# A change to a kernel

A Trainium2 kernel in raw Bass. Each change is traced through the code before it is run; then its result is given, and at the end why.

## The inputs

From the reference program:

~~~python
D_MODEL = 1024
BATCH = 1
SEQ = 256
DEPTH = 2
CHUNK = 64
Q_BLOCK = 128
HEAD_DIM = 64
A_HEADS = 8
A_KV_HEADS = 2
A_WINDOW = 128
A_WINDOW_CHUNKS = A_WINDOW // CHUNK
B_HEADS = 8
FORGET_BIAS_INIT = 2.0
C_HEADS = D_MODEL // (2 * HEAD_DIM)
A_Q = A_HEADS * HEAD_DIM
A_KV = A_KV_HEADS * HEAD_DIM
B_W = B_HEADS * HEAD_DIM
EVEN_IN = A_Q + 2 * A_KV + 3 * B_W + B_HEADS
EVEN_MIX = A_Q + B_W
C_QK = 2 * C_HEADS * HEAD_DIM
C_V = C_HEADS * 2 * HEAD_DIM
ODD_IN = 2 * C_QK + C_V
D_FF = 2816
N_EXPERTS = 8
TOP_K = 2
D_FF_EXPERT = 3584
MOE_BLOCK = 256
N_EVEN = (DEPTH + 1) // 2
N_ODD = DEPTH // 2
ALPHA = (2.0 * DEPTH) ** 0.25
BETA = (8.0 * DEPTH) ** -0.25
LN_EPS = 1e-5
RMS_EPS = 1e-5
NEG_INF = -1e30
kernel_name = "hybrid_swa_fox_diffattn_moe_deepnorm"
_drawn_inputs = setup_inputs
def setup_inputs(seed: int = 0) -> dict:
    key = jax.random.key(seed)
    ks = iter(jax.random.split(key, 32))
    def nrm(shape, scale):
        return scale * jax.random.normal(next(ks), shape, jnp.float32)
    D = D_MODEL
    return {
        "x": nrm((BATCH, SEQ, D), 1.0),
        "e_w_in": nrm((N_EVEN, D, EVEN_IN), D ** -0.5),
        "e_b_forget": FORGET_BIAS_INIT + nrm((N_EVEN, B_HEADS), 0.1),
        "e_sinks": nrm((N_EVEN, A_HEADS), 0.5),
        "e_w_out": nrm((N_EVEN, EVEN_MIX, D), BETA * EVEN_MIX ** -0.5),
        "e_ln1_g": 1.0 + nrm((N_EVEN, D), 0.02),
        "e_ln1_b": nrm((N_EVEN, D), 0.02),
        "e_w_gate": nrm((N_EVEN, D, D_FF), D ** -0.5),
        "e_w_up": nrm((N_EVEN, D, D_FF), D ** -0.5),
        "e_w_down": nrm((N_EVEN, D_FF, D), BETA * D_FF ** -0.5),
        "e_ln2_g": 1.0 + nrm((N_EVEN, D), 0.02),
        "e_ln2_b": nrm((N_EVEN, D), 0.02),
        "o_w_in": nrm((N_ODD, D, ODD_IN), D ** -0.5),
        "o_lambda_q1": nrm((N_ODD, HEAD_DIM), 0.1),
        "o_lambda_k1": nrm((N_ODD, HEAD_DIM), 0.1),
        "o_lambda_q2": nrm((N_ODD, HEAD_DIM), 0.1),
        "o_lambda_k2": nrm((N_ODD, HEAD_DIM), 0.1),
        "o_subln_g": 1.0 + nrm((N_ODD, 2 * HEAD_DIM), 0.02),
        "o_w_out": nrm((N_ODD, C_V, D), BETA * C_V ** -0.5),
        "o_ln1_g": 1.0 + nrm((N_ODD, D), 0.02),
        "o_ln1_b": nrm((N_ODD, D), 0.02),
        "o_w_router": nrm((N_ODD, D, N_EXPERTS), D ** -0.5),
        "o_w_gate": nrm((N_ODD, N_EXPERTS, D, D_FF_EXPERT), D ** -0.5),
        "o_w_up": nrm((N_ODD, N_EXPERTS, D, D_FF_EXPERT), D ** -0.5),
        "o_w_down": nrm((N_ODD, N_EXPERTS, D_FF_EXPERT, D), BETA * D_FF_EXPERT ** -0.5),
        "o_ln2_g": 1.0 + nrm((N_ODD, D), 0.02),
        "o_ln2_b": nrm((N_ODD, D), 0.02),
    }
def setup_inputs(seed=0):
    import zlib
    import numpy as np
    out = dict(_drawn_inputs(seed))
    spreads = {}
    factors = {'e_b_forget': 64.0,
     'e_sinks': 8.0,
     'o_lambda_q1': 3.264,
     'o_lambda_k1': 5.007,
     'o_lambda_q2': 3.233,
     'o_lambda_k2': 4.407,
     'o_subln_g': 7.521,
     'o_ln2_g': 7.793,
     'o_ln2_b': 7.844}
    for name, (base, spread) in spreads.items():
        noise = np.random.default_rng([zlib.crc32(name.encode()), seed]).standard_normal(out[name].shape)
        drawn = base * np.exp(spread * noise) if base else spread * noise
        out[name] = __import__('jax').numpy.asarray(drawn.astype(out[name].dtype))
    for name, factor in factors.items():
        out[name] = (out[name] * factor).astype(out[name].dtype)
    return out
~~~

## The kernel

This version passes the check below. Parts that the changes do not touch are left out, as marked.

~~~python
from contextlib import ExitStack
import numpy as np
import concourse.bass as bass
from concourse import mybir
ALU = mybir.AluOpType
ACT = mybir.ActivationFunctionType
AX_X = mybir.AxisListType.X
F32 = mybir.dt.float32
F32R = mybir.dt.float32r
I32 = mybir.dt.int32
P = 128
D = 1024
TOK = 256
TB = TOK // P
# ... lines 15 to 21 left out
D_FFE = 3584
# ... lines 23 to 28 left out
EC = D_FFE // 512
# ... lines 30 to 35 left out
PER_EXP = 6 * EC
SPLIT_AHEAD = 3
N_MOE = N_EXP * PER_EXP
# ... lines 39 to 41 left out
assert N_DENSE % DENSE_SLOTS == 0 and PER_EXP % SLOTS == 0
assert N_DENSE % SPLIT_AHEAD == 0 and PER_EXP % SPLIT_AHEAD == 0
FFN_ORDER = []
for _c in range(FC):
    FFN_ORDER += [("gate", _c), ("up", _c)] + ([("down", _c - 1)] if _c else [])
FFN_ORDER.append(("down", FC - 1))
# ... lines 48 to 56 stand in the diff
GROUPS = [("A", 0, 0), ("A", 1, 0), ("B", 0, 0), ("B", 1, 0),
          ("C", 0, 0), ("C", 1, 0), ("C", 0, 1), ("C", 1, 1)]
TR_BEFORE = [0]
for _kind, _qblk, _map in GROUPS:
    TR_BEFORE.append(TR_BEFORE[-1] + (2 * (_qblk + 1) if _kind != "C" or _map == 1 else 0))
# ... lines 62 to 64 left out
def hidden_after(what, c):
    if what == "up" and c in (0, FC - 1):
        return c
    if what == "down" and c + 1 < FC - 1:
# ... lines 69 to 74 left out
        return k % DENSE_SLOTS, k // DENSE_SLOTS + 1
    return moe_slot(k - N_DENSE)
def moe_slot(m):
    s = (m + DENSE_SLOTS) % SLOTS
# ... lines 79 to 85 stand in the diff
    with ExitStack() as ctx:
        def sb(name, shape, dt=F32):
            return ctx.enter_context(nc.sbuf_tensor(name, shape, dt))
        def sem(name):
            return ctx.enter_context(nc.semaphore(name))
# ... lines 91 to 94 left out
        acc = sb("acc", [P, TB, D])
        xt = sb("xt", [P, KT, 2, TOK], F32R)
        xth, xtl = xt[:, :, 0, :], xt[:, :, 1, :]
        hth = sb("hth", [P, 512], F32R)
        htl = sb("htl", [P, 512], F32R)
        htmp = sb("htmp", [P, 512])
# ... lines 101 to 103 left out
        ohot_t = sb("ohot_t", [P, TOK], F32R)
# ... lines 105 to 123 left out
        cum_rows = nc.dram_tensor("cum_rows", (8, TOK), F32, kind="Internal").ap()
# ... lines 125 to 129 left out
        x_rows = nc.dram_tensor("x_rows", (TOK, D), F32, kind="Internal").ap()
        extra = raw[:, DENSE_SLOTS * UNIT:]
        qa = extra[:, 0:1024].rearrange("p (b t) -> p b t", t=TOK)
        ka = extra[:, 1024:1536].rearrange("p (b t) -> p b t", t=TOK)
        qb = extra[:, 1536:2560].rearrange("p (b t) -> p b t", t=TOK)
        kb = extra[:, 2560:3584].rearrange("p (b t) -> p b t", t=TOK)
        ve = extra[:, 3584:4864].rearrange("p (t n) -> p t n", t=TB)
        fz = extra[:, 5376:5520].rearrange("p (i n) -> p i n", n=16)
        qo = extra[:, 0:2048].rearrange("p (b t) -> p b t", t=TOK)
        ko = extra[:, 2048:4096].rearrange("p (b t) -> p b t", t=TOK)
        vo = extra[:, 4096:6144].rearrange("p (t n) -> p t n", t=TB)
        S = [extra[:, 6144 + 2048 * i:8192 + 2048 * i].rearrange("p (h n) -> p h n", h=8) for i in range(2)]
        spare = biasb[:, :, :].rearrange("p h n -> p (h n)")
        xg = spare[:, 2048:3072]
# ... lines 144 to 146 left out
        def hidden(c):
            if c < FC - 1:
                return [t[:, :].rearrange("p (k n) -> p k n", k=2) for t in (hth, htl)]
            return xth[:, 0:2, :], xtl[:, 0:2, :]
        cum_t = biasb[0:8, 0, 0:TOK]
# ... lines 152 to 155 left out
        gate_sum = htmp[:, :].rearrange("p (k n) -> p k n", k=2)
        up_sum = work[:, 256:768].rearrange("p (k n) -> p k n", k=2)
        picked = [spare[:, D * i:D * i + D] for i in range(3)] + [y]
        xo = raw[:, (LAST_SLOT + 1) * UNIT:(LAST_SLOT + 2) * UNIT].rearrange("p (t n) -> p t n", t=TB)
        bias = work[:, 0:B_END]
        xt_plain = [spare[:, 2048 - D * tb:3072 - D * tb].rearrange("p (k n) -> p k n", k=KT) for tb in range(TB)]
        lam_in = extra[:, 5520:5712].rearrange("p (i n) -> p i n", n=DH)
        lam_in2 = biasb[:, 0, 0:DH]
        ohot = work[:, 1024:1280].rearrange("p (t s) -> p t s", t=TB)
# ... lines 165 to 177 stand in the diff
            return ps[5 + nn][:, :].rearrange("p (k n) -> p k n", k=4)
        rt = [spare[:, 16 * i:16 * i + 16].rearrange("p (t n) -> p t n", t=TB) for i in range(16)]
        r1 = [spare[:, 256 + 2 * i:258 + 2 * i] for i in range(9)]
        ident = con[:, C_ID:C_ID + 128]
# ... lines 182 to 185 left out
        ps = [ctx.enter_context(nc.psum_tensor(f"ps{i}", [P, 512], F32)) for i in range(8)]
# ... lines 187 to 257 left out
        g0_ps = sem("first_gather_parts_in_psum")
        g0_hi = sem("first_gather_parts_hi_ready")
        flag_rdy = sem("flag_ready")
        m_silu = sem("expert_silu")
        m_h = sem("expert_hidden")
# ... lines 263 to 268 stand in the diff
        pick_in = sem("picked_rows_in")
        zeros_rdy = sem("zeros_ready")
        slots_zero = sem("x_slots_zeroed")
        x_to_rdy = sem("x_slot_rows_known")
        x_put = sem("x_put_to_slots")
# ... lines 274 to 328 left out
        def _(sp):
# ... lines 330 to 334 left out
            sp.dma_start(x[:, 1, :], x_in[0, P:TOK, :]).then_inc(x_here[1], 16)
# ... lines 336 to 354 left out
            with sp.Fori(0, N_EXP - 1) as e:
                for j in range(PER_EXP):
# ... lines 357 to 359 left out
                    sp.wait_ge(lo_rdy, e * PER_EXP + (N_DENSE + j + 1))
                    load(w_moe[e * PER_EXP + (SLOTS + j)], moe_slot(SLOTS + j)[0])
            for m in range(SLOTS + (N_EXP - 1) * PER_EXP, N_MOE):
                if m == SLOTS + (N_EXP - 1) * PER_EXP + 4:
# ... lines 364 to 375 left out
            with sp.If(more > 0):
# ... lines 377 to 379 left out
                with sp.Fori(N_EXP, 2 * N_EXP - 1) as e:
                    for j in range(PER_EXP):
                        sp.wait_ge(lo_rdy, e * PER_EXP + (N_DENSE + j + 1))
                        load(w_moe[(e - N_EXP) * PER_EXP + (SLOTS + j)], moe_slot(SLOTS + j)[0])
                for m in range(SLOTS + (N_EXP - 1) * PER_EXP, N_PASS1):
# ... lines 385 to 391 left out
        def _(pool):
            pool.wait_ge(q0_hi, 1)
            pool.tensor_tensor(wlo[:, 0, 0:UNIT // 4], raw[:, 0:UNIT // 4], whi[:, 0, 0:UNIT // 4].bitcast(F32),
                               ALU.subtract).then_inc(q0_lo, 1)
# ... lines 396 to 416 left out
            def gather_rows(n):
                pool.wait_ge(ix_rdy, n - (N_EXP - 1))
                pool.wait_ge(ga_ps, n)
                pool.indirect_dma_start(out=xg, out_offset=None, in_=x_rows[:, :],
                                        in_offset=bass.IndirectOffsetOnAxis(ap=slot_tok[:, 0:1], axis=0),
                                        bounds_check=TOK - 1, oob_is_err=False).then_inc(ga_in, 16)
# ... lines 423 to 425 left out
            for tb in range(TB):
                pool.wait_ge(src_rdy, 7 + tb)
                pool.tensor_copy(acc[:, tb, :].rearrange("p (q k r) -> p q k r", q=4, k=KT),
# ... lines 429 to 431 left out
            for i in range(2 * TB):
                pool.indirect_dma_start(out=x_slots[:, :],
                                        out_offset=bass.IndirectOffsetOnAxis(ap=x_to[:, i:i + 1], axis=0),
                                        in_=acc[:, i // 2, :], in_offset=None,
                                        bounds_check=N_EXP * P - 1, oob_is_err=False).then_inc(x_put, 16)
            pool.wait_ge(x_put, 16 * 2 * TB)
            for n in range(1, N_EXP):
                pool.wait_ge(ga_ps, n)
                for q in range(4):
# ... lines 441 to 446 stand in the diff
            for i in range(2 * TB):
                pool.indirect_dma_start(out=picked[i], out_offset=None, in_=y_rows[:, :],
                                        in_offset=bass.IndirectOffsetOnAxis(ap=pick_row[:, i:i + 1], axis=0),
                                        bounds_check=N_EXP * P - 1, oob_is_err=False).then_inc(pick_in, 16)
# ... lines 451 to 463 left out
        def _(pe):
# ... lines 465 to 472 left out
            def turn(t, tiles=range(4), wait=True):
                src = acc if t in (1, 4) else x
# ... lines 475 to 498 left out
            def to_rows(k, bank, t=None, blocks=range(2)):
                h, l = as_cols(whi, k), as_cols(wlo, k)
                for b in blocks:
                    for kt in range(KT):
# ... lines 503 to 505 left out
                        r = three(ps[bank][:, b * TOK:(b + 1) * TOK], h[:, kt, c], l[:, kt, c],
                                  xth[:, kt, :], xtl[:, kt, :], kt == 0, kt == KT - 1)
                return r
            def to_rows_wide(k, bank, t=None):
                h, l = as_cols(whi, k), as_cols(wlo, k)
                for b in range(2):
                    for kt in range(KT):
# ... lines 513 to 516 left out
                        r = mm(ps[bank + b][:, 0:TOK], l[:, kt, c], xth[:, kt, :], start=False, stop=kt == KT - 1)
# ... lines 518 to 530 left out
            def to_cols(k, bank, n, blocks=range(TB)):
                h, l = as_cols(whi, k), as_cols(wlo, k)
                for tb in blocks:
                    for kt in range(KT):
# ... lines 535 to 539 left out
                        r = three(ps[bank][:, tb * 256:tb * 256 + n], xth[:, kt, t], xtl[:, kt, t],
                                  h[:, kt, 0:n], l[:, kt, 0:n], kt == 0, kt == KT - 1)
                return r
            def to_halves(k, second, seen, i):
                h, l = as_half(whi, k), as_half(wlo, k)
                for tb in range(TB):
# ... lines 546 to 548 left out
                    for n in range(4):
                        kt = 4 * second + n
                        r = three(ps[4 + tb][:, :], xth[:, kt, t], xtl[:, kt, t], h[:, n, :], l[:, n, :],
# ... lines 552 to 603 left out
            def cumulate():
# ... lines 605 to 608 left out
                o = ps[7][0:8, 0:TOK]
                mm(o[:, 0:P], logf[:, 0, :], tri, start=True, stop=True)
                mm(o[:, P:TOK], logf[:, 0, :], ones, start=True, stop=False)
                mm(o[:, P:TOK], logf[:, 1, :], tri, start=False, stop=True).then_inc(cum_ps, 1)
# ... lines 613 to 713 left out
            def down(c, tb, k):
# ... lines 715 to 727 left out
            for i, (what, c) in enumerate(FFN_ORDER):
# ... lines 729 to 742 left out
                else:
                    if c:
                        pe.wait_ge(f_gate if what == "gate" else f_up, c)
# ... lines 746 to 822 left out
            def scatter(n, tb):
# ... lines 824 to 826 left out
                for nn in range(2):
# ... lines 828 to 831 left out
                    mm(bank[:, :], ohot_t[:, tb * P:(tb + 1) * P], out_half(xth, nn), start=True, stop=False)
                    mm(bank[:, :], ohot_t[:, tb * P:(tb + 1) * P], out_half(xtl, nn),
                       start=False, stop=True).then_inc(sc_ps, 1)
            def scatter_last(n, nn):
# ... lines 836 to 843 left out
                for tb in range(TB):
                    mm(ps[TAIL_BANKS[2 * nn + tb]][:, :], ohot_t[:, tb * P:(tb + 1) * P], out_half(xth, nn),
# ... lines 846 to 848 left out
                for tb in range(TB):
                    mm(ps[TAIL_BANKS[2 * nn + tb]][:, :], ohot_t[:, tb * P:(tb + 1) * P], out_half(xtl, nn),
                       start=False, stop=True).then_inc(tail_ps, 1)
            def expert(e, last=False, again=False):
                def hidden_t(c):
                    pe.wait_ge(m_h, e * EC + (c + 1))
                    if c == 0 and again:
                        pe.wait_ge(sc_acc, e * 4 - (4 * N_EXP - 4))
                    for i in range(4):
                        r = pe.transpose(ps[4][:, i * P:(i + 1) * P], htmp[:, i * P:(i + 1) * P], ident)
                    r.then_inc(m_tr, 1)
                def down(c, half, j, r2, n):
                    hh, hl = expert_hidden(c, 2 * half + r2)
                    cc = slice(n * 512, n * 512 + 512)
                    return three(ps[5 + n][:, :], hh, hl, as_rows(whi, j)[:, r2, cc], as_rows(wlo, j)[:, r2, cc],
                                 c == 0 and half == 0 and r2 == 0, c == EC - 1 and half == 1 and r2 == 1)
                for j, (what, c, half) in enumerate(EXP_ORDER):
# ... lines 866 to 870 left out
                    pe.wait_ge(lo_rdy, e * PER_EXP + (N_DENSE + j + 1))
                    if what == "down":
                        if half == 0:
                            pe.wait_ge(m_lo, e * EC + (c + 1))
                        if c == 0 and half == 0:
                            pe.wait_ge(ye_rdy, e * 2 + 1)
                        if last and j == PER_EXP - 2:
                            for r2 in range(2):
                                r = down(c, 0, j, r2, 0)
                        elif last and j == PER_EXP - 1:
                            for r2 in range(2):
                                r = down(c, 1, j, r2, 0)
                            r.then_inc(y_half, 1)
                            for r2 in range(2):
                                r = down(c, 0, j - 1, r2, 1)
                            scatter_last(N_EXP, 0)
                            for r2 in range(2):
                                r = down(c, 1, j, r2, 1)
                        else:
                            for i in range(4):
                                r = down(c, half, j, i // 2, i % 2)
                    else:
                        bank = ps[(0 if what == "gate" else 2) + c % 2]
                        h, l = as_half(whi, j), as_half(wlo, j)
                        for i in range(4):
                            kt = 4 * half + i
                            r = three(bank[:, :], xth[:, kt, 0:P], xtl[:, kt, 0:P], h[:, i, :], l[:, i, :],
                                      kt == 0, kt == KT - 1)
                    r.then_inc(w_used, 1)
                    if j == 1 and again:
                        scatter(e, 0)
                    if j == 3 and again:
                        scatter(e, 1)
                    if j == 5 and (last or again):
                        if again:
                            pe.wait_ge(sc_acc, e * 4 - (4 * N_EXP - 3))
                        else:
                            pe.wait_ge(oh_rdy, 2)
                        for tb in range(TB):
                            r = pe.transpose(ps[7][:, tb * P:(tb + 1) * P], ohot[:, tb, :], ident)
                        r.then_inc(oht_ps, 1)
# ... lines 912 to 920 stand in the diff
            first_gather()
            with pe.Fori(0, N_EXP - 1) as e:
                expert(e)
            expert(N_EXP - 1, True)
# ... lines 925 to 927 left out
            with pe.If(more > 0):
# ... lines 929 to 931 left out
                with pe.Fori(N_EXP, 2 * N_EXP) as e:
                    expert(e, again=True)
# ... lines 934 to 938 left out
        def _(act):
            A = act.activation
            def hi(wait, used, j, slot):
# ... lines 942 to 944 left out
                A(unit(whi, j), raw[:, slot * UNIT:(slot + 1) * UNIT], ACT.Copy).then_inc(hi_rdy, 1)
# ... lines 946 to 951 left out
            def turned(t, tiles=range(4)):
                for i in tiles:
                    tb, half, bank = tile_of(t, i)
                    act.wait_ge(xt_ps, 4 * t + i + 1)
                    A(xt_plain[tb][:, 4 * half:4 * half + 4, :] if t == 5 else
                      xth[:, 4 * half:4 * half + 4, tb * P:(tb + 1) * P],
                      ps[bank][:, :].rearrange("p (k n) -> p k n", k=4), ACT.Copy,
# ... lines 959 to 966 left out
            def norm_root(n, tb):
                st = stats[:, tb, :]
                act.wait_ge(mean_rdy, 2 * n + tb + 1)
                link(A(spare[:, 1024:2048], acc[:, tb, :], ACT.Square, bias=st[:, 3:4], accum_out=st[:, 4:5]))
# ... lines 971 to 991 left out
            def probs_out(g):
# ... lines 993 to 997 left out
                for half in range(2):
                    for kt in range(GROUPS[g][1] + 1):
# ... lines 1000 to 1002 left out
                        A(PT[g][:, kt, half * 512:(half + 1) * 512], ps[prob_banks(g)[n % 2]][:, :],
                          ACT.Copy).then_inc(pt_ev, 1)
# ... lines 1005 to 1019 left out
            def evac_values(o, i, pair):
                for tb in range(TB):
# ... lines 1022 to 1025 left out
                    A(o[:, tb, :], ps[4 + tb][:, :], ACT.Copy).then_inc(in_ev, 1)
            def evac_even(i):
# ... lines 1028 to 1033 left out
                if i == 0:
                    A(ve[:, :, 0:A_KV], b[:, :, 0:A_KV], ACT.Copy)
                    r = A(fz[:, 0, :].rearrange("p (t n) -> p t n", t=TB), b[:, :, A_KV:A_KV + 8], ACT.Copy)
                elif i < 3:
                    for s in range(2):
                        blk = 2 * (i - 1) + s
                        r = A(qa[:, blk, :], b[:, s, :], ACT.Copy, scale=con[:, C_QS + blk:C_QS + blk + 1])
                elif i == 3:
                    A(ka[:, 0, :], b[:, 0, :], ACT.Copy)
                    A(ka[0:64, 1, :], b[64:128, 0, :], ACT.Copy)
                    r = A(ka[64:128, 1, :], b[0:64, 0, :], ACT.Copy)
                elif i < 6:
                    r = A(qb[:, 2 * (i - 4):2 * (i - 4) + 2, :], b, ACT.Copy, scale=DH ** -0.5)
                else:
                    r = A(kb[:, 2 * (i - 6):2 * (i - 6) + 2, :], b, ACT.Copy)
                r.then_inc(in_ev, 1)
            def evac_odd(i):
# ... lines 1051 to 1058 left out
                if i % 4 < 2:
                    for s in range(2):
                        r = A(qo[:, blk + s, :], b[:, s, :], ACT.Copy,
                              scale=con[:, C_QS + (blk + s) % 4:C_QS + (blk + s) % 4 + 1])
                else:
                    r = A(ko[:, blk:blk + 2, :], b, ACT.Copy)
# ... lines 1065 to 1067 left out
            A(lam[:, 0:1], con[:, 0:1], ACT.Copy)
            act.wait_ge(first_in, 16)
            A(whi[:, 0, 0:UNIT // 4], raw[:, 0:UNIT // 4], ACT.Copy).then_inc(q0_hi, 1)
            turned(0, (0,))
            A(whi[:, 0, UNIT // 4:UNIT // 2], raw[:, UNIT // 4:UNIT // 2], ACT.Copy).then_inc(q1_hi, 1)
            turned(0, (1,))
            act.wait_ge(loaded[0], 16)
            A(whi[:, 0, UNIT // 2:UNIT], raw[:, UNIT // 2:UNIT], ACT.Copy).then_inc(hi_rdy, 1)
            turned(0, (2, 3))
            act.wait_ge(second_in, 16)
            A(whi[:, 1, 0:UNIT // 2], raw[:, UNIT:UNIT + UNIT // 2], ACT.Copy).then_inc(second_hi, 1)
            act.wait_ge(loaded[1], 16)
            A(whi[:, 1, UNIT // 2:UNIT], raw[:, UNIT + UNIT // 2:2 * UNIT], ACT.Copy).then_inc(hi_rdy, 1)
            split(2)
            act.wait_ge(table_in, 16)
            for k in range(N_DENSE):
# ... lines 1084 to 1089 left out
                if K_FFN <= k < K_IN_O:
                    what, c = FFN_ORDER[k - K_FFN]
                    if what == "gate":
# ... lines 1093 to 1095 left out
                        for b in range(2):
                            A(gate_sum[:, b, :], ps[b][:, TOK:], ACT.Copy).then_inc(f_part, 1)
                        act.wait_ge(f_gate, c + 1)
                        A(htmp[:, :], htmp[:, :], ACT.Silu).then_inc(f_silu, 1)
                    if what == "up":
# ... lines 1101 to 1103 left out
                        for b in range(2):
                            A(up_sum[:, b, :], ps[2 + b][:, TOK:], ACT.Copy).then_inc(f_part, 1)
                    n = hidden_after(what, c)
                    if n is not None:
# ... lines 1108 to 1111 left out
                        A(hidden(n)[0], gate_sum, ACT.Copy).then_inc(f_hi, 1)
# ... lines 1113 to 1116 left out
                if k == 3:
                    act.wait_ge(cum_ps, 2)
                    A(cum_t, ps[7][0:8, 0:TOK], ACT.Copy).then_inc(cum_rdy, 1)
# ... lines 1120 to 1137 left out
                if k == K_OUT_O - 1:
                    for tb in range(TB):
                        if tb == 1:
                            act.wait_ge(o_ps, VALUE_ORDER.index(7) + 1)
                            for h, o in enumerate(heads_in_psum(1)):
                                r = A(spare[:, (8 + h) * P:(9 + h) * P], o, ACT.Square, accum_out=var[:, 1, h:h + 1])
# ... lines 1144 to 1147 left out
                        for h in range(4, 8):
                            r = A(acc[:, tb, h * P:(h + 1) * P], heads_in_psum(tb)[h], ACT.Copy,
# ... lines 1150 to 1153 left out
            act.wait_ge(top_v, 1)
            A(r1[3], r1[2], ACT.Exp).then_inc(top_s, 1)
            def gathered(n):
                for q in range(2):
# ... lines 1158 to 1175 stand in the diff
                            act.wait_ge(y_half, 1)
                            A(out_half(xth, 0), out_bank(0), ACT.Copy).then_inc(ye_rdy, 1)
                        act.wait_ge(w_used, e * PER_EXP + (N_DENSE + j + 1))
                        if not (last or again):
                            act.wait_ge(y_out, e * 16 + 16)
                        for nn in range(1 if last else 0, 2):
                            A(out_half(xth, nn) if last or again else y[:, nn * 512:(nn + 1) * 512].rearrange(
                                "p (k n) -> p k n", k=4), out_bank(nn), ACT.Copy).then_inc(ye_rdy, 1)
                    if j == 6 and last:
                        A(acc[:, :, :], x[:, :, :], ACT.Copy, scale=ALPHA).then_inc(acc_rdy, 1)
                    if j < PER_EXP - 3 or not last:
                        hi(e * (16 * (PER_EXP // SLOTS)) + 16 * n, e * PER_EXP + (N_DENSE + j + 1), j, s)
                    if j == 6 and (last or again):
# ... lines 1189 to 1197 stand in the diff
                        A(stats[:, 1, 5:6], eps[:, 0:1], ACT.Sqrt)
            for q in range(4):
                if q < 3:
                    act.wait_ge(g0_ps, q + 1)
                else:
                    act.wait_ge(ga_ps, 1)
                r = A(xth[:, 2 * q:2 * q + 2, 0:P], part_bank(q)[:, 0:2 * P].rearrange("p (k n) -> p k n", k=2), ACT.Copy)
# ... lines 1205 to 1207 left out
            A(stats[:, 1, 5:6], eps[:, 0:1], ACT.Silu)
# ... lines 1209 to 1214 left out
            with act.If(more > 0):
# ... lines 1216 to 1218 left out
                A(stats[:, 1, 5:6], eps[:, 0:1], ACT.Silu)
                gathered(N_EXP)
                with act.Fori(N_EXP, 2 * N_EXP) as e:
                    expert(e, again=True)
# ... lines 1223 to 1228 left out
        def _(dve):
# ... lines 1230 to 1234 left out
            def lo(count, j, slot):
                dve.wait_ge(hi_rdy, count)
                dve.tensor_tensor(unit(wlo, j), raw[:, slot * UNIT:(slot + 1) * UNIT],
                                  unit(whi, j).bitcast(F32), ALU.subtract).then_inc(lo_rdy, 1)
# ... lines 1239 to 1243 left out
            def turned(t, tiles=range(4)):
                for i in tiles:
# ... lines 1246 to 1249 left out
                    if t == 4:
                        dve.scalar_tensor_tensor(out=xtl[part], in0=plain, scalar=sub_g[:, 0:1],
                                                 in1=xth[part].bitcast(F32), op0=ALU.mult,
                                                 op1=ALU.subtract).then_inc(xtl_rdy, 1)
                    else:
                        dve.tensor_tensor(xtl[part], plain, xth[part].bitcast(F32), ALU.subtract).then_inc(xtl_rdy, 1)
            def score_max(g):
# ... lines 1257 to 1263 left out
                for i, h in enumerate(SCORE_ORDER):
                    dve.wait_ge(s_ps, 4 * g + i // 2 + 1)
                    bank, c0 = score_at(h)
                    dve.tensor_tensor_reduce(
# ... lines 1268 to 1271 left out
                        op0=ALU.subtract if kind == "B" else ALU.add, op1=ALU.max,
# ... lines 1273 to 1280 left out
            def head_out(g):
# ... lines 1282 to 1289 left out
                o = acc[:, qblk, (0 if kind == "A" else 512):(512 if kind == "A" else 1024)]
# ... lines 1291 to 1308 left out
            def head_norm(qblk):
                if qblk == 0:
                    for half, bank in enumerate(OUT_BANKS[6]):
                        if half == 0:
                            dve.wait_ge(o_left, 1)
                        else:
                            dve.wait_ge(o_ps, VALUE_ORDER.index(6) + 1)
                        link(dve.tensor_copy(spare[:, half * 512:(half + 1) * 512], ps[bank][:, :]))
                        for h in range(4 * half, 4 * half + 4):
                            r = dve.tensor_tensor_reduce(out=spare[:, (16 + h) * P:(17 + h) * P], in0=heads_in_psum(0)[h],
                                                         in1=spare[:, h * P:(h + 1) * P], scale=1.0, scalar=0.0,
# ... lines 1320 to 1324 left out
            def head_norm_end(qblk):
# ... lines 1326 to 1329 left out
                dve.tensor_tensor(acc[:, qblk, 0:512].rearrange("p (h n) -> p h n", h=4),
# ... lines 1331 to 1389 left out
            dve.memset(htmp[:, 0:P], 0.0).then_inc(zeroed, 1)
# ... lines 1391 to 1408 left out
            for k in range(N_DENSE):
# ... lines 1410 to 1415 left out
                if K_FFN <= k < K_IN_O:
                    what, c = FFN_ORDER[k - K_FFN]
                    if what != "down":
                        n0, o, done = (0, gate_sum, f_gate) if what == "gate" else (2, up_sum, f_up)
                        for b in range(2):
                            dve.wait_ge(f_part, 4 * c + n0 + b + 1)
                            r = dve.tensor_tensor(o[:, b, :], ps[n0 + b][:, 0:TOK], o[:, b, :], ALU.add)
                        r.then_inc(done, 1)
                    if what == "up":
# ... lines 1425 to 1428 left out
                    if n is not None:
                        h, l = hidden(n)
                        dve.wait_ge(f_hi, n + 1)
                        dve.tensor_tensor(l, gate_sum, h.bitcast(F32), ALU.subtract).then_inc(f_lo, 1)
# ... lines 1433 to 1436 left out
                if k == 5:
                    dve.wait_ge(cum_in, 16)
                    for h in range(8):
                        for b in range(TB):
                            c = slice(P * b, P * b + P * (b + 1))
                            r = dve.scalar_tensor_tensor(
                                out=biasb[:, h, c], in0=cum_all[:, h, 0:P * (b + 1)],
                                scalar=cumtok[:, b, h:h + 1], in1=bias[:, B_B + P * b:B_B + P * b + P * (b + 1)],
                                op0=ALU.subtract, op1=ALU.subtract)
                    r.then_inc(bb_rdy, 1)
                    dve.wait_ge(bb_rdy, 1)
                if k == 0:
                    dve.wait_ge(small_in, 5 * 16)
                    link(dve.tensor_scalar(snk[:, 1, :], snk[:, 0, :], -1.0, None, ALU.mult))
                    link(dve.tensor_tensor_reduce(out=htmp[:, 0:DH], in0=lam_in[:, 0, :], in1=lam_in[:, 1, :], scale=1.0,
                                                  scalar=0.0, op0=ALU.mult, op1=ALU.add, accum_out=lam[:, 0:1]))
                    dve.tensor_tensor_reduce(out=htmp[:, DH:2 * DH], in0=lam_in[:, 2, :], in1=lam_in2, scale=1.0,
# ... lines 1454 to 1460 left out
                if k == 1:
                    dve.wait_ge(lam_s, 1)
                    link(dve.tensor_tensor(lam[:, 2:3], lam[:, 1:2], lam[:, 0:1], ALU.subtract))
# ... lines 1464 to 1469 left out
                    link(dve.tensor_tensor(fz[:, 5, :], fz[:, 2, :], fz[:, 5, :], ALU.subtract))
# ... lines 1471 to 1474 left out
                if k == 1:
# ... lines 1476 to 1479 left out
                    dve.tensor_tensor(logf[:, :, :], fz[:, 8, :].rearrange("p (t n) -> p t n", t=TB),
                                      fz[:, 7, :].rearrange("p (t n) -> p t n", t=TB), ALU.subtract).then_inc(fg_v, 1)
# ... lines 1482 to 1495 left out
            def second_unit_lo(part):
# ... lines 1497 to 1499 left out
                return dve.tensor_tensor(unit(wlo, j)[:, c], raw[:, s * UNIT:(s + 1) * UNIT][:, c],
                                         unit(whi, j)[:, c].bitcast(F32), ALU.subtract)
# ... lines 1502 to 1521 left out
            dve.tensor_tensor(r1[2], lg2[:, :, 1], lg2[:, :, 0], ALU.subtract).then_inc(top_v, 1)
# ... lines 1523 to 1528 left out
            def slot_rows():
# ... lines 1530 to 1532 left out
                link(dve.tensor_tensor(oh2, chosen, oh1, ALU.subtract))
# ... lines 1534 to 1538 left out
            def expert_out_lo(n, last):
                for nn in range(2):
                    dve.wait_ge(ye_rdy, 2 * n + (nn + 2))
                    r = dve.tensor_tensor(out_half(xtl, nn), out_bank(nn), out_half(xth, nn).bitcast(F32), ALU.subtract)
                    if nn == 1:
                        r.then_inc(yl_rdy, 1)
                    elif last:
# ... lines 1546 to 1551 left out
            def gathered(n):
                dve.wait_ge(ga_hi, n + 1)
                for q in range(2):
                    part = (slice(None), slice(4 * q, 4 * q + 4), slice(0, P))
                    r = dve.tensor_tensor(xtl[part], ps[1 + 2 * q][:, :].rearrange("p (k n) -> p k n", k=4),
                                          xth[part].bitcast(F32), ALU.subtract)
                    r.then_inc(ga_left if q == 0 else ga_lo, 1)
            def rows_turned(n, half):
                if half == 0:
                    dve.wait_ge(ga_in, n * 64)
                else:
                    dve.wait_ge(m_h, n * EC - 1)
# ... lines 1564 to 1567 left out
            def scattered(n, tb):
                for nn in range(2):
                    i = 2 * tb + nn
                    o = acc[:, tb, nn * 512:(nn + 1) * 512]
# ... lines 1572 to 1574 left out
                                             op0=ALU.mult, op1=ALU.add).then_inc(sc_acc, 1)
            def scattered_last(n, nn):
                for tb in range(TB):
                    o = acc[:, tb, nn * 512:(nn + 1) * 512]
                    dve.wait_ge(tail_ps, 4 * (n // N_EXP - 1) + 2 * nn + tb + 1)
# ... lines 1580 to 1590 stand in the diff
            def picked_sum(i):
                if i == 0:
                    dve.wait_ge(pick_in, 16 * 2 * TB)
                o = acc[:, i // 2, :]
                link(dve.scalar_tensor_tensor(out=o, in0=picked[i], scalar=pick_gate[:, i:i + 1], in1=o,
                                              op0=ALU.mult, op1=ALU.add))
            def expert(e, last=False, again=False):
                for j, (what, c, half) in enumerate(EXP_ORDER):
                    if last and j in ROWS_AT:
                        gates_and_rows(ROWS_AT.index(j))
                    if last and j in PICK_AT:
                        picked_sum(PICK_AT.index(j))
                    if j == 1 and again:
                        scattered(e, 0)
# ... lines 1605 to 1619 stand in the diff
                        one_hot(e, e)
                    if j == 6 and again:
                        dve.wait_ge(oht_ps, e - (N_EXP - 2))
                        one_hot(e + 1, e + 1)
# ... lines 1624 to 1630 stand in the diff
            for q in range(4):
                if q < 3:
                    dve.wait_ge(g0_hi, q + 1)
                else:
                    dve.wait_ge(ga_hi, 1)
                part = (slice(None), slice(2 * q, 2 * q + 2), slice(0, P))
                r = dve.tensor_tensor(xtl[part], part_bank(q)[:, 0:2 * P].rearrange("p (k n) -> p k n", k=2),
                                      xth[part].bitcast(F32), ALU.subtract)
# ... lines 1639 to 1679 left out
            def last_norm(n):
# ... lines 1681 to 1684 left out
                for tb in range(TB):
                    dve.wait_ge(mean_rdy, 2 * n + tb + 1)
                    r = dve.scalar_tensor_tensor(out=xo[:, tb, :], in0=acc[:, tb, :], scalar=stats[:, tb, 3:4],
# ... lines 1688 to 1702 left out
            with dve.If(more > 0):
# ... lines 1704 to 1711 left out
                with dve.Fori(N_EXP, 2 * N_EXP) as e:
                    expert(e, again=True)
# ... lines 1714 to 1718 left out
def constants():
# ... lines 1720 to 1729 left out
    c[:, C_TOK:C_TOK + TB] = np.arange(TOK).reshape(TB, P).T
    t, s = np.arange(TOK)[:, None], np.arange(TOK)[None, :]
# ... lines 1732 to 1734 left out
    for at, valid in ok.items():
        full = np.where(valid, 0.0 if at == B_B else near, -1e30 if at == B_B else -1e34)
        b[:, at:at + P] = full[0:P, 0:P]
        b[:, at + P:at + BIAS_W] = full[P:TOK, :]
# ... lines 1739 to 1748 left out
def dense_stream(e_w_in, e_w_out, e_w_gate, e_w_up, e_w_down, o_w_in, o_w_out):
# ... lines 1750 to 1756 left out
    gate, up, down = col_units(e_w_gate), col_units(e_w_up), row_units(e_w_down)
    part = {"gate": gate, "up": up, "down": down}
# ... lines 1759 to 1762 left out
def expert_stream(w_gate, w_up, w_down):
    out = np.empty((N_MOE + SPLIT_AHEAD, P, UNIT), w_gate.dtype)
    for e in range(N_EXP):
        for j, (what, c, half) in enumerate(EXP_ORDER):
            if what == "down":
                r = c * 512 + half * 256
                u = w_down[e, r:r + 256].reshape(2, P, D)
            else:
                w = w_gate if what == "gate" else w_up
                u = w[e, half * 512:half * 512 + 512, c * 512:(c + 1) * 512].reshape(4, P, 512)
            out[e * PER_EXP + j] = u.transpose(1, 0, 2).reshape(P, UNIT)
# ... lines 1774 to 1803 left out
~~~

## The check

Each version is built for the chip and then run in the instruction-level simulator with its race detector on. The run must end, and the outputs must be finite and agree with the reference within bounds. A version can fail by a data race, a semaphore race, a deadlock, NaN or inf, wrong values, a read of memory that it has not written, or a refusal by the build. The simulator fills memory that was never written with NaN and refuses most reads of bytes that still belong to an earlier tile.

## Change 1, to the kernel above

~~~diff
--- before.py
+++ after.py
@@ -48,9 +48,15 @@
 EXP_ORDER = []
 for _c in range(EC):
     EXP_ORDER += [("gate", _c, 0), ("gate", _c, 1), ("up", _c, 0), ("up", _c, 1)]
-    if _c:
-        EXP_ORDER += [("down", _c - 1, 0), ("down", _c - 1, 1)]
-EXP_ORDER += [("down", EC - 1, 0), ("down", EC - 1, 1)]
+    if _c > 1:
+        EXP_ORDER += [("down", _c - 2, 0), ("down", _c - 2, 1)]
+for _c in (EC - 2, EC - 1):
+    EXP_ORDER += [("down", _c, 0), ("down", _c, 1)]
+MOVED = EC - 1
+UP_END = [EXP_ORDER.index(("up", _c, 1)) for _c in range(EC)]
+MOVE_AT = {UP_END[_c] + 1: _c for _c in range(MOVED)}
+SQUARES_AT = {UP_END[_c] + 5: _c for _c in range(MOVED)}
+HIDDEN_AT = {UP_END[_c] + 6: _c for _c in range(MOVED)}
 C_ID, C_TRI, C_QS, C_IOTA, C_REV, C_TOK, C_ROW, C_END = 0, 128, 384, 388, 516, 524, 526, 534
 BIAS_W = 384
 B_A, B_B, B_C, B_END = 0, 384, 768, 1152
@@ -79,7 +85,7 @@
     return s, (N_DENSE // DENSE_SLOTS if s < DENSE_SLOTS else 0) + m // SLOTS + 1
 LAST_SLOT = moe_slot(N_MOE - SLOTS)[0]
 TAIL_BANKS = (7, 4, 0, 2)
-ROWS_TURN = (PER_EXP - 10, PER_EXP - 9)
+ROWS_TURN = (PER_EXP - 11, PER_EXP - 10)
 PICK_AT = (26, 29, 32, 35)
 ROWS_AT = (0, 2, 4, 6, 8, 10, 12)
 def trunk(nc, x_in, w_dense, w_moe, cst, bias_cst, vec_rows, sinks, b_forget, lam_rows, subln, w_router, out):
@@ -165,13 +171,18 @@
         def out_half(t, nn):
             return t[:, 4 - 4 * nn:8 - 4 * nn, P:TOK]
         def expert_hidden(c, f):
-            if c < EC - 1:
+            if c < EC - 1 and c % 2 == 0:
                 return hth[:, f * P:(f + 1) * P], htl[:, f * P:(f + 1) * P]
-            return xth[:, f, P:TOK], xtl[:, f, P:TOK]
+            f0 = 4 if c < EC - 1 else 0
+            return xth[:, f0 + f, P:TOK], xtl[:, f0 + f, P:TOK]
         def expert_hidden_all(c):
-            if c < EC - 1:
+            if c < EC - 1 and c % 2 == 0:
                 return [t[:, :].rearrange("p (k n) -> p k n", k=4) for t in (hth, htl)]
-            return [t[:, 0:4, P:TOK] for t in (xth, xtl)]
+            f0 = 4 if c < EC - 1 else 0
+            return [t[:, f0:f0 + 4, P:TOK] for t in (xth, xtl)]
+        h_rows = [htmp[:, :], spare[:, 512:1024]]
+        h_moved = [spare[:, 1024:1536], spare[:, 1536:2048]]
+        h_turned = [acc[:, 0, 0:512], acc[:, 0, 512:1024]]
         def part_bank(q):
             return ps[(2, 3, 6, 5)[q]]
         def out_bank(nn):
@@ -263,6 +274,7 @@
         m_tr = sem("expert_hidden_t_in_psum")
         m_hi = sem("expert_hidden_hi")
         m_lo = sem("expert_hidden_lo")
+        h_in = sem("expert_hidden_moved")
         xr_out = sem("x_rows_written")
         y_out = sem("expert_out_rows_written")
         pick_rdy = sem("picked_rows_known")
@@ -441,6 +453,11 @@
                     pool.dma_start(xg[32 * q:32 * q + 32, :].rearrange("s (u c) -> s u c", u=4),
                                    x_slots[n * P:(n + 1) * P, 256 * q:256 * q + 256].rearrange(
                                        "(u s) c -> s u c", u=4)).then_inc(ga_in, 16)
+                for c in range(MOVED):
+                    h, l = expert_hidden_all(c)
+                    pool.wait_ge(m_hi, (n - 1) * EC + c + 1)
+                    pool.tensor_tensor(l, h_turned[c % 2].rearrange("p (k n) -> p k n", k=4), h.bitcast(F32),
+                                       ALU.subtract).then_inc(m_lo, 1)
             pool.wait_ge(pick_rdy, 1)
             pool.wait_ge(y_out, 16 * N_EXP)
             pool.wait_ge(ga_ps, N_EXP)
@@ -912,9 +929,9 @@
                     if j == 8 and again:
                         pe.wait_ge(oht_rdy, e - (N_EXP - 2))
                         find_rows(e + 1)
-                    if (what, half) == ("gate", 1) and c:
+                    if (what, half) == ("gate", 1) and c and (last or again):
                         hidden_t(c - 1)
-                    if j == PER_EXP - 4:
+                    if j == PER_EXP - 5:
                         hidden_t(EC - 1)
                     if j == PER_EXP - 3 and again:
                         turn_rows(e + 1)
@@ -1158,18 +1175,29 @@
                     act.wait_ge(ga_ps, n + 1)
                     r = A(xth[:, 4 * q:4 * q + 4, 0:P], ps[1 + 2 * q][:, :].rearrange("p (k n) -> p k n", k=4), ACT.Copy)
                 r.then_inc(ga_hi, 1)
-            def gated(e, j, c):
+            def gated(e, j, c, moved):
                 act.wait_ge(w_used, e * PER_EXP + (N_DENSE + j + 1))
-                A(htmp[:, :], ps[c % 2][:, :], ACT.Silu).then_inc(m_silu, 1)
-            def hidden_hi(e, c):
+                if moved:
+                    A(h_rows[c % 2].rearrange("p (q f r) -> p f q r", q=4, f=4),
+                      ps[c % 2][:, :].rearrange("p (f q r) -> p f q r", q=4, f=4), ACT.Silu).then_inc(m_silu, 1)
+                else:
+                    A(htmp[:, :], ps[c % 2][:, :], ACT.Silu).then_inc(m_silu, 1)
+            def hidden_hi(e, c, moved=False):
                 act.wait_ge(m_tr, e * EC + (c + 1))
-                A(expert_hidden_all(c)[0], ps[4][:, :].rearrange("p (k n) -> p k n", k=4), ACT.Copy).then_inc(m_hi, 1)
+                A(expert_hidden_all(c)[0], (h_turned[c % 2] if moved else ps[4][:, :]).rearrange("p (k n) -> p k n", k=4),
+                  ACT.Copy).then_inc(m_hi, 1)
+            def hidden_move(e, c):
+                act.wait_ge(m_h, e * EC + (c + 1))
+                for q in range(4):
+                    for u in range(4):
+                        act.dma_start(h_moved[c % 2][32 * q:32 * q + 32, P * u:P * u + P],
+                                      h_rows[c % 2][32 * u:32 * u + 32, P * q:P * q + P]).then_inc(h_in, 16)
             def expert(e, last=False, again=False):
                 for j, (what, c, half) in enumerate(EXP_ORDER):
                     s, n = moe_slot(j + SPLIT_AHEAD)
                     if (what, half, c) == ("up", 1, EC - 1):
-                        gated(e, j, c)
-                    if j == PER_EXP - 4:
+                        gated(e, j, c, False)
+                    if j == PER_EXP - 5:
                         hidden_hi(e, EC - 1)
                     if j == PER_EXP - 1:
                         if last:
@@ -1189,9 +1217,13 @@
                         act.wait_ge(oht_ps, e - (N_EXP - 2))
                         A(ohot_t[:, :], ps[7][:, 0:256], ACT.Copy).then_inc(oht_rdy, 1)
                     if (what, half) == ("up", 1) and c < EC - 1:
-                        gated(e, j, c)
-                    if (what, half) == ("gate", 1) and c:
+                        gated(e, j, c, not (last or again))
+                    if (what, half) == ("gate", 1) and c and (last or again):
                         hidden_hi(e, c - 1)
+                    if j in MOVE_AT and not (last or again):
+                        hidden_move(e, MOVE_AT[j])
+                    if j in HIDDEN_AT and not (last or again):
+                        hidden_hi(e, HIDDEN_AT[j], True)
                     if j == PER_EXP - 3 and not last:
                         gathered(e + 1)
                     if j == PER_EXP - 3 and last:
@@ -1580,11 +1612,26 @@
                     dve.scalar_tensor_tensor(out=o, in0=ps[TAIL_BANKS[2 * nn + tb]][:, :],
                                              scalar=gates[:, tb, n:n + 1], in1=o, op0=ALU.mult, op1=ALU.add,
                                              accum_out=stats[:, tb, nn:nn + 1]).then_inc(tail_acc, 1)
-            def gated(e, c):
+            def gated(e, c, moved):
                 dve.wait_ge(m_silu, e * EC + (c + 1))
-                dve.tensor_tensor(htmp[:, :], htmp[:, :], ps[2 + c % 2][:, :], ALU.mult).then_inc(m_h, 1)
-            def hidden_lo(e, c):
+                if moved:
+                    h = h_rows[c % 2].rearrange("p (q f r) -> p f q r", q=4, f=4)
+                    dve.tensor_tensor(h, h, ps[2 + c % 2][:, :].rearrange("p (f q r) -> p f q r", q=4, f=4),
+                                      ALU.mult).then_inc(m_h, 1)
+                else:
+                    dve.tensor_tensor(htmp[:, :], htmp[:, :], ps[2 + c % 2][:, :], ALU.mult).then_inc(m_h, 1)
+            def hidden_squares(e, c):
+                dve.wait_ge(h_in, e * (256 * MOVED) + 256 * (c + 1))
+                if c == 0:
+                    dve.wait_ge(x_put, 16 * 2 * TB)
+                if c > 1:
+                    dve.wait_ge(m_lo, e * EC + (c - 1))
+                dve.transpose(h_turned[c % 2].rearrange("p (f u s) -> p f u s", f=4, u=4),
+                              h_moved[c % 2].rearrange("p (u f r) -> p f u r", f=4, u=4)).then_inc(m_tr, 1)
+            def hidden_lo(e, c, after_moved=False):
                 dve.wait_ge(m_hi, e * EC + (c + 1))
+                if after_moved:
+                    dve.wait_ge(m_lo, e * EC + MOVED)
                 h, l = expert_hidden_all(c)
                 dve.tensor_tensor(l, ps[4][:, :].rearrange("p (k n) -> p k n", k=4), h.bitcast(F32),
                                   ALU.subtract).then_inc(m_lo, 1)
@@ -1605,15 +1652,17 @@
                     if j == 3 and again:
                         scattered(e, 1)
                     if (what, half, c) == ("up", 1, EC - 1):
-                        gated(e, c)
-                    if j == PER_EXP - 4:
-                        hidden_lo(e, EC - 1)
+                        gated(e, c, False)
+                    if j == PER_EXP - 5:
+                        hidden_lo(e, EC - 1, not (last or again))
                     if j == PER_EXP - 1 and (last or again):
                         expert_out_lo(e, last)
                     if j < PER_EXP - 3 or not last:
                         lo(e * PER_EXP + (N_DENSE + j + SPLIT_AHEAD + 1), j, moe_slot(j + SPLIT_AHEAD)[0])
                     if (what, half) == ("up", 1) and c < EC - 1:
-                        gated(e, c)
+                        gated(e, c, not (last or again))
+                    if j in SQUARES_AT and not (last or again):
+                        hidden_squares(e, SQUARES_AT[j])
                     if j in ROWS_TURN and not (last or again):
                         rows_turned(e + 1, ROWS_TURN.index(j))
                     if j == 3 and last:
@@ -1624,7 +1673,7 @@
                     if j == 9 and again:
                         dve.wait_ge(ix_ps, e - (N_EXP - 2))
                         dve.tensor_copy(slot_tok[:, :], ps[7][:, 256:257]).then_inc(ix_rdy, 1)
-                    if (what, half) == ("gate", 1) and c:
+                    if (what, half) == ("gate", 1) and c and (last or again):
                         hidden_lo(e, c - 1)
                     if j == PER_EXP - 3 and not last:
                         gathered(e + 1)
~~~

### Trace

1. Hunks in order.
 - `EXP_ORDER` delays each `down` by one more chunk, and index tables are added.
 - `ROWS_TURN` becomes (31, 32).
 - `expert_hidden` gives odd chunks `xth/xtl[:, 4:8, P:TOK]`. New views are `h_rows` (`htmp`, `spare[512:1024]`), `h_moved` (`spare[1024:2048]`) and `h_turned` (`acc[:, 0, :]`).
 - Semaphore `h_in` is added.
 - Pool computes the low part for moved chunks and increments `m_lo`.
 - PE skips `hidden_t` for moved chunks, and the last one goes to j=37.
 - ACT: `gated` permutes its write, `hidden_move` issues 16 DMAs, and `hidden_hi` reads `h_turned`.
 - DVE: `gated` is permuted, `hidden_squares` is new, and `hidden_lo` gets an extra wait.

2. The tables with EC=7, PER_EXP=42: chunks 0 and 1 take j=0..7; chunk 2 takes 8..11 with down(0) at 12,13; chunk 3 takes 14..17 with down(1) at 18,19; and so on, chunk 6 at 32..35 with down(4) at 36,37, down(5) at 38,39 and down(6) at 40,41. `UP_END` = 3,7,11,17,23,29,35. Moves fall at 4,8,12,18,24,30; squares at 8,12,16,22,28,34; hidden parts at 9,13,17,23,29,35. The unit count stays 42, and `dense`/`moe` slots do not shift. `expert_stream` follows `EXP_ORDER`, so weights match.

3. Does PE lose protection of the gate and up banks when `hidden_t` goes? Gate of chunk 2 at j=8 rewrites `ps[0]`. PE waits `lo_rdy` for unit 8. DVE makes that in its trip j=5 (SPLIT_AHEAD 3), after `gated(e, 0)` at trip 3, which waited for `m_silu`. Reads of `ps[0]` and `ps[2]` are therefore finished first. The same distance holds for chunk 6 at j=32: unit 32 is split in trip 29, after `gated` of chunk 4 at trip 23. Closed.

4. Do two engines on `m_lo` mix? Pool gives increments 1..6 of each moved expert, DVE the seventh, behind `dve.wait_ge(m_lo, e * EC + MOVED)`. Next expert's Pool increment needs `m_hi`, which ACT reaches after its later work on that expert's chunk 0. PE's j=40 consumer and the following chain put it after DVE's increment. `m_tr` is similar: PE's `hidden_t(6)` needs `m_h` = 7, which DVE sends after squares of chunk 5. Both close.

5. Buffer reuse. `h_turned[0]` is rewritten by squares(2), which waits `m_lo` ≥ 7e+1, Pool's low part of chunk 0; that followed ACT's read through `m_hi`. `hth` is rewritten by hidden_hi(2) at j=17, after down(0) at 12,13, and ACT's `hi` waits on `w_used` for those. `acc[:, 0, :]` is still the source of the scatter, and `if c == 0: dve.wait_ge(x_put, 16 * 2 * TB)` covers that with 64. No clash is visible in the printed lines; those around `spare` users and `rows_turned` are partly left out.

6. Layout: silu writes `p (q f r)` from `p (f q r)`. DMA (q,u) takes partitions 32u.. and columns 128q.. to partitions 32q.. and columns 128u... After it, partition 32q+s', block u, columns (f,r) hold row 32u+s', hidden feature f*128+32q+r. Transposing 32×32 blocks gives partition 32q+r, column (f,u,s): feature on partitions, row 32u+s. This equals the four PE transposes. The Trainium skill's VectorE page gives the 32×32 block transpose SBUF to SBUF; it does not say how the builder takes these 3-free-dim patterns.

7. The new semaphore. Each move posts 16 DMAs × 16 = 256 on `h_in`, six chunks giving 1536 per expert, which agrees with `e * (256 * MOVED) + 256 * (c + 1)`. Does every wait see only its own chunk's increments? Take e=0.
 - ACT at j=4 issues the 16 DMAs of chunk 0 after `m_h` ≥ 1.
 - ACT at j=7 runs `gated` for chunk 1, and DVE at trip 7 multiplies, giving `m_h` = 2.
 - DVE at trip 8 waits `h_in` ≥ 256.
 - ACT at j=8 waits only `m_h` ≥ 2 and issues 16 DMAs of chunk 1.
 
 DVE's `m_h` = 2 is posted before its `h_in` wait. ACT first learns of chunk 0's squares in hidden_hi(0), at j=9, one trip after move(1).

8. Could another wait on ACT between j=4 and j=8 order it? The ones there are `hi`'s waits on loads and `w_used`, and silu's `w_used`. PE's units up to 7 depend on weight splits of earlier trips and on no hidden chunk of this expert, since down(0) is at j=12. Nothing there follows from `h_in`. So 512 can be outstanding while the wait asks for 256.

9. What that permits: completion is not FIFO per issuing engine, and the Trainium skill's DMA page warns that with two DMAs in flight on one semaphore, early completions of the later one can fill the earlier one's count. So increments of chunk 1 can meet chunk 0's wait while a block of `h_moved[0]` is still in flight. The 16 DMAs of one chunk sharing a semaphore would be harmless, because their full sum is awaited.

10. Other trips. Move(2) at j=12 follows hidden_hi(0) at 9, but squares(1) is at DVE trip 12 and hidden_hi(1) at ACT 13; `m_h` = 3 comes from DVE trip 11, so the same gap exists. Move(3) at j=18 follows hidden_hi(2) at 17, which needs `m_tr` from squares(2): ordered. Moves 4 and 5 at 24 and 30 follow hidden_hi(3) at 23 and hidden_hi(4) at 29: ordered. Next expert's move(0) follows hidden_hi(5) at 35. The gap is therefore at chunks 0/1 and 1/2 in every moved expert.

11. Weighing: values, buffer reuse and shared `m_lo`/`m_tr` hold up. The `h_in` wait that chunk 1's DMAs can satisfy is structural, present from the first expert on any schedule as a missing order. A data race on `h_moved[0]` and `h_rows[0]` would be its consequence, met after it. The forecast is a semaphore race on `h_in`.

Verdict before the run: it fails with a semaphore race (chance of passing: 9 in 100).

### Result

The version failed with a semaphore race.

~~~text
SemaphoreRace: DVE (I-8655) waits for semaphore $193 expert_hidden_moved >= 256, which can be met by Activation (I-6973) (incremented it to 16), Activation (I-6974) (incremented it to 32), Activation (I-6975) (incremented it to 48), Activation (I-6976) (incremented it to 64), Activation (I-6977) (incremented it to 80), Activation (I-6978) (incremented it to 96), Activation (I-6979) (incremented it to 112), Activation (I-6980) (incremented it to 128), Activation (I-6981) (incremented it to 144), Activation (I-6982) (incremented it to 160), Activation (I-6983) (incremented it to 176), Activation (I-6984) (incremented it to 192), Activation (I-6985) (incremented it to 208), Activation (I-6986) (incremented it to 224), Activation (I-6987) (incremented it to 240), Activation (I-6988) (incremented it to 256) and also by Activation (I-7014) (incremented it to 272), Activation (I-7015) (incremen
~~~

## Trying a fix

Step 7 found it. In the message, DVE (I-8655) waits for `expert_hidden_moved >= 256`; Activation (I-6973) to (I-6988) bring 256, and (I-7014) onwards are chunk 1's DMAs. The printed list is cut at (I-7015). Step 10's second gap, chunks 1 and 2, needs the same order.

~~~diff
--- before.py
+++ after.py
@@ -1189,4 +1189,6 @@
             def hidden_move(e, c):
                 act.wait_ge(m_h, e * EC + (c + 1))
+                if c:
+                    act.wait_ge(m_tr, e * EC + c)
                 for q in range(4):
                     for u in range(4):
~~~

`squares(c - 1)` increments `m_tr` after its `h_in` wait, so chunk c's DMAs now follow that wait. The new risk is a deadlock: ACT stops at j=8 and j=12 for DVE's squares of those trips. ACT's `hi` stands before the move there, so DVE's `lo` can pass and reach the squares. What remains is a fault that the first one hid, in left-out users of `spare` or `acc`, or wrong values from the block transpose. Chance of passing: 77 in 100.

The patched version passed the check.

The run confirms that ordering `hidden_move` behind the previous chunk's squares removes the race and brings no deadlock; the patched version was not run on a chip. It cures the fault with more order than needed: chunk 1's move no longer overlaps chunk 0's wait and transpose, nor chunk 2's move those of chunk 1, although `h_moved` has two halves. At j=18, 24 and 30 an earlier `hidden_hi` already gives the order. Splitting `h_in` by `c % 2` is another place to mend.

## Why change 1 failed

The rule, from the message and the simulator's check: where a wait counts DMA increments, as here, an increment that it does not count must be ordered after that wait or after the increments that it counts. A chip could be harmed, since the Trainium skill's DMA page reports stale reads when in-flight DMAs share a semaphore. Before the change PE transposed every hidden chunk, and its increments of `m_tr` came from one engine in order, with no DMA among them.

The trace in hindsight. The forecast was right. Steps 7 to 10 decided it: the 256 per chunk, the 1536 per expert and the two gaps recount correctly.

Step 7 is false in "waits only `m_h` ≥ 2": at j=8 ACT first runs `hi`, passed a load count and the `w_used` count of unit 8. Step 8 names those waits but stops at units up to 7. Unit 8's split is made in DVE trip 5, so the missing order stands; the body of `hi` is left out. Step 1 overstates that each `down` is delayed: down(0) to down(4) come one chunk later, while down(5) and down(6) keep j=38 to 41; nothing in the forecast hangs on it.

Step 5 leaned partly on left-out lines for `spare` and `rows_turned`. The patched version keeps those buffers and the transpose patterns of step 6, which settles both doubts for this check.

To carry over. When DMAs for alternating buffers count on one semaphore, check whether the issuer can start the next batch both before the consumer's wait for the previous one has passed and before all increments of the previous one have arrived; if so, make the issuer wait for something that the consumer posts after its own wait, or for the previous batch's full count, or give each buffer in flight its own semaphore, as the Trainium skill's DMA page advises.
